# A change to a kernel

A Trainium2 kernel in raw Bass. Each change is traced through the code before it is run; then its result is given, and at the end why.

## The inputs

From the reference program:

~~~python
D_MODEL = 1024
BATCH = 1
SEQ = 512
DEPTH = 2
NSA_HEADS = 8
NSA_KV_HEADS = 2
NSA_GROUP = NSA_HEADS // NSA_KV_HEADS
HEAD_DIM = 64
ROPE_DIMS = HEAD_DIM // 4
ROPE_THETA = 500000.0
CMP_BLOCK = 32
CMP_STRIDE = 16
CMP_HIDDEN = 2 * HEAD_DIM
SLC_BLOCK = 64
SLC_TOPK = 16
WINDOW = 512
Q_BLOCK = 128
SLC_Q_CHUNK = 32
NSA_WIDTH = NSA_HEADS * HEAD_DIM
KV_WIDTH = NSA_KV_HEADS * HEAD_DIM
S5_WIDTH = 256
S5_GROUP_CH = 16
S5_GROUPS = S5_WIDTH // S5_GROUP_CH
S5_STATE = 64
N_BRANCHES = 2
N_EXPERT_GROUPS = 4
EXPERTS_PER_GROUP = 8
N_EXPERTS = N_EXPERT_GROUPS * EXPERTS_PER_GROUP
EXPERT_TOP_K = 2
EXPERT_FF = 512
MOE_BLOCK = 128
RMS_EPS = 1e-6
NEG_BIG = -1e30
IN_COLS = NSA_WIDTH + 6 * KV_WIDTH + 3 * NSA_HEADS + S5_WIDTH + N_BRANCHES * D_MODEL
kernel_name = 'hybrid_nsa_s5_hiermoe_trunk'
~~~

The reference program's inputs, by name, type and shape:

~~~text
x: float32 [1, 512, 1024]
positions: int32 [1, 512]
norm_mix: float32 [2, 1024]
norm_ffn: float32 [2, 1024]
w_in: float32 [2, 1024, 3608]
q_gain: float32 [2, 64]
k_gain: float32 [2, 64]
cmp_k_pos: float32 [2, 32, 64]
cmp_k_w1: float32 [2, 2048, 128]
cmp_k_w2: float32 [2, 128, 64]
cmp_v_pos: float32 [2, 32, 64]
cmp_v_w1: float32 [2, 2048, 128]
cmp_v_w2: float32 [2, 128, 64]
s5_a_re: float32 [2, 16, 64]
s5_a_im: float32 [2, 16, 64]
s5_log_dt: float32 [2, 16]
s5_b_re: float32 [2, 16, 64, 16]
s5_b_im: float32 [2, 16, 64, 16]
s5_c_re: float32 [2, 16, 16, 64]
s5_c_im: float32 [2, 16, 16, 64]
s5_d: float32 [2, 256]
s5_glu: float32 [2, 256, 512]
proj_nsa: float32 [2, 512, 1024]
proj_s5: float32 [2, 256, 1024]
w_out: float32 [2, 1024, 1024]
router_group: float32 [2, 1024, 4]
router_group_bias: float32 [2, 4]
router_expert: float32 [2, 1024, 32]
router_expert_bias: float32 [2, 32]
expert_gate: float32 [2, 32, 1024, 512]
expert_up: float32 [2, 32, 1024, 512]
expert_down: float32 [2, 32, 512, 1024]
~~~

## The kernel

This version passes the check below. Parts that the changes do not touch are left out, as marked.

~~~python
from contextlib import ExitStack
import numpy as np
import concourse.bass as bass
from concourse import mybir
F32 = mybir.dt.float32
I32 = mybir.dt.int32
ALU = mybir.AluOpType
ACT = mybir.ActivationFunctionType
AX = mybir.AxisListType
P = 128
D = 1024
S = 512
NT = S // P
KD = D // P
DEPTH = 2
HEADS = 8
KVH = 2
GRP = HEADS // KVH
DH = 64
HALF = 8
NCMP = 31
CSTR = 16
# ... lines 23 to 28 stand in the diff
CAP = 64
PAIRS = NE // 2
NR = 4 + NE
# ... lines 32 to 36 left out
TWO_PI = 2 * np.pi
# ... lines 38 to 42 left out
CHUNKS = ([("w_in", C_U, KD, CW), ("w_in", C_KC, KD, CW), ("w_in", C_Q, KD, CW), ("w_in", C_Q + CW, KD, CW),
           ("w_in", C_KS, KD, CW), ("w_in", C_KS + CW, KD, CW)]
          + [("w_in", C_GA + CW * j, KD, CW) for j in range(8)]
# ... lines 46 to 61 stand in the diff
UNITS = [(qt, j, br) for qt in range(NT) for j in range(KVH) for br in range(3)]
def key_tiles(unit):
    qt, j, br = unit
# ... lines 65 to 67 left out
def trunk(nc, a, out):
    with ExitStack() as ctx:
        def sb(name, shape, dt=F32):
            return ctx.enter_context(nc.sbuf_tensor(name, shape, dt))
        sems = []
        def sem(name, layer=True):
            s = ctx.enter_context(nc.semaphore(name))
            if layer:
                sems.append(s)
            return s
        x = sb("x", [P, NT, D])
        h = sb("h", [P, NT, D])
        hT = sb("hT", [P, KD, S])
# ... lines 81 to 85 left out
        def view(at_kb, *shape):
            n = int(np.prod(shape))
            v = arena[:, int(at_kb * KB):int(at_kb * KB) + n]
            names = "abcd"[:len(shape)]
            if len(shape) == 1:
                return v
            return v.rearrange(f"p ({' '.join(names)}) -> p {' '.join(names)}", **dict(zip(names, shape)))
        gate_w = [gate_a[:, :, :], view(0, KD, FF)]
        up_w = [view(16, KD, FF), view(32, KD, FF)]
        down_w = [view(48, KF, D), view(64, KF, D)]
        xrow = view(80, D)
        xg = view(88, KD, 2 * CAP)
        hid = view(97, FF)
        actT = view(84, KF, P)
        silu = view(86, FF)
        yslot = view(92, D)
        ytok = [view(4 * i, D) for i in range(2 * NT)]
        ring = [view(8 * i, KD * CW) for i in range(NRING)]
        gates = view(24, 16, S)
        qn = view(56, 2, 12 * DH)
        qT = view(62, GRP, S)
        kT = view(70, 2, S)
        k2 = view(74, 4, S)
        w1 = view(82, 2, 16, P)
        prob = view(74, 2, GRP, S)
        pT = view(90, 4, S)
# ... lines 112 to 124 stand in the diff
        sq = spare[:, 0:D]
# ... lines 126 to 133 stand in the diff
        w2 = view(109, 2, DH)
        rt = view(100, 8, NT, NE)
        member = view(104, NT, NE)
        lg = view(106, NT, NR)
        ident = sb("ident", [P, P])
        causal = sb("causal", [P, P])
        before = sb("before", [P, P])
# ... lines 141 to 158 left out
        k_gain = sb("k_gain", [P, DH])
        cpos = sb("cpos", [P, 2, CSTR])
        w_r = sb("w_r", [P, KD, NR])
# ... lines 162 to 170 stand in the diff
        hb = sb("hb", [P, 2])
        kcT = sb("kcT", [P, NCMP + 1])
        nmax = sb("nmax", [P, 2, GRP])
# ... lines 174 to 181 left out
        table = view(96, P + 1).bitcast(I32)
        slot_tok = view(96.75, 1).bitcast(I32)
        MAXR = S // CAP
        h_rows = nc.dram_tensor("h_rows", (S, D), F32, kind="Internal").ap()
        y_rows = nc.dram_tensor("y_rows", (PAIRS * P, D), F32, kind="Internal").ap()
        tab_rows = nc.dram_tensor("tab_rows", (P * MAXR * PAIRS, 1), I32, kind="Internal").ap()
        cnt = sb("cnt", [P, 10])
        rounds = sb("rounds", [P, 1], I32)
        bank = ctx.enter_context(nc.psum_tensor("bank", [P, 8, 512], F32))
# ... lines 191 to 200 left out
        s5_in = sem("s5_in")
# ... lines 202 to 206 left out
                norm[w, n] = sem(f"{w}_{n}")
        pj_done = sem("pj_done")
        pj_evac = sem("pj_evac")
# ... lines 210 to 223 stand in the diff
        qk_root = sem("qk_root")
        qk_ready = sem("qk_ready")
        kcn_ready = sem("kcn_ready")
# ... lines 227 to 268 left out
        w_round = sem("w_round")
        comb_step = sem("comb_step")
        y_tok = [sem(f"y_tok{i}") for i in range(2 * NT)]
# ... lines 272 to 278 stand in the diff
            if c < 14:
                return pj_done, GIDX[("gate", 2 * (c - 6) + 1)] + 1
            if c < 17:
# ... lines 282 to 290 left out
            def sync(self, n=None):
                self.eng.wait_ge(self.s, self.n if n is None else n)
            def do(self, ins):
                self(ins)
                self.sync()
        def wait_reg(eng, s, value):
            eng.wait_ge(s, value)
            eng.sem_inc(tick, 1)
# ... lines 299 to 301 left out
        def lay(name, l):
            ap = a[name]
            if len(ap.shape) == 2:
                return ap[bass.ds(l, 1), :].rearrange("o n -> (o n)")
            if len(ap.shape) == 3:
                return ap[bass.ds(l, 1), :, :].rearrange("o m n -> (o m) n")
            return ap[bass.ds(l, 1), :, :, :].rearrange("o g m n -> (o g) m n")
        block = ctx.enter_context(nc.Block())
        @block.gpsimd
        def _(pool):
# ... lines 312 to 335 left out
            with pool.Fori(0, DEPTH) as l:
# ... lines 337 to 376 left out
                pool.sem_inc(cleared, 1)
        @block.sync
        def _(sp):
            sp.dma_start(x[:, :, :], a["x"][0].rearrange("(t p) d -> p t d", p=P)).then_inc(x_in, 16)
            sp.wait_ge(dve_const, N_DVE_CONST)
# ... lines 382 to 386 left out
            with sp.Fori(0, DEPTH) as l:
                def small(s, dst, src):
                    sp.dma_start(dst, src, allow_slow_non_contiguous=True).then_inc(s, 16)
                def weights(c):
# ... lines 391 to 393 left out
                    dst = ring[c % NRING].rearrange("p (k n) -> p k n", k=k)
                    if name == "proj_nsa":
                        src = lay(name, l)[:, col:col + n].rearrange("(j g d) n -> j d g n", j=KVH, g=GRP)
                        for j in range(KVH):
                            for g in range(GRP):
                                sp.dma_start(dst[DH * j:DH * j + DH, g, :], src[j, :, g, :]).then_inc(ring_in[c % NRING], 16)
                    else:
                        src = lay(name, l)[:, col:col + n].rearrange("(k p) n -> p k n", p=P)
                        sp.dma_start(dst, src).then_inc(ring_in[c % NRING], 16)
                small(gain_in, g_mix[:, :], lay("norm_mix", l).rearrange("(k p) -> p k", p=P))
                small(gain_in, g_ffn[:, :], lay("norm_ffn", l).rearrange("(p k) -> p k", p=P))
                weights(0)
                for i, name in enumerate(("s5_a_re", "s5_a_im")):
                    small(s5_in, sa[:, i, :], lay(name, l).rearrange("(t g) n -> (g n) t", g=2))
                dts = lay("s5_log_dt", l).rearrange("(t g) -> g t", g=2)
                for g in range(2):
                    small(s5_in, sa[DH * g:DH * g + DH, 2, :], dts[g:g + 1, :].broadcast_to([DH, NST]))
                for i, name in enumerate(("s5_b_re", "s5_b_im")):
                    small(s5_in, sbm[:, i, :, :], lay(name, l).rearrange("(t g) n c -> (g n) t c", g=2))
                for i, name in enumerate(("s5_c_re", "s5_c_im")):
                    cv = lay(name, l).rearrange("(k j g) c n -> k j g c n", k=2, g=2)
                    for k in range(2):
                        for j in range(4):
# ... lines 417 to 423 stand in the diff
                        small(mix_in, w1[:, i, m:m + 8, :],
                              lay(f"cmp_{c}_w1", l).rearrange("(m p) n -> p m n", p=P)[:, m:m + 8, :])
                    small(mix_in, cpos[:, i, :], lay(f"cmp_{c}_pos", l).rearrange("(m e) d -> (e d) m", e=2))
                    small(mix_in, w2[:, i, :], lay(f"cmp_{c}_w2", l))
                small(mix_in, w_ng[:, :, :], lay("w_in", l)[:, C_G:C_G + 24].rearrange("(k p) n -> p k n", p=P))
                small(mix_in, q_gain[:, :], lay("q_gain", l).partition_broadcast(P))
                small(mix_in, k_gain[:, :], lay("k_gain", l).partition_broadcast(P))
                small(mix_in, w_r[:, :, 0:4], lay("router_group", l).rearrange("(p k) n -> p k n", p=P))
                small(mix_in, w_r[:, :, 4:NR], lay("router_expert", l).rearrange("(p k) n -> p k n", p=P))
                small(mix_in, b_r[:, 0:4], lay("router_group_bias", l).partition_broadcast(P))
                small(mix_in, b_r[:, 4:NR], lay("router_expert_bias", l).partition_broadcast(P))
                small(mix_in, w_glu, lay("s5_glu", l).rearrange("(k p) n -> p k n", p=P))
# ... lines 436 to 439 left out
                def load_pair(p, it):
                    for n in ("gate", "up", "down"):
                        for e in range(2):
                            row = (l * NE + p * 2 + e)
                            dst, free, landed = {"gate": (gate_w[e], gate_free, gate_in[e]),
                                                 "up": (up_w[e], up_free, up_in[e]),
                                                 "down": (down_w[e], down_free, down_in[e])}[n]
                            src = a["expert_" + n][bass.ds(row, 1), :, :].rearrange("o (p k) n -> p (o k) n", p=P)
                            if it is not None:
                                wait_reg(sp, free, it)
                            sp.dma_start(dst, src).then_inc(landed, 16)
# ... lines 451 to 465 left out
        def _(pe):
# ... lines 467 to 484 left out
            def group(g):
                i = GIDX[g]
                if i >= NBANK:
                    pe.wait_ge(pj_evac, i - NBANK + 1)
                b = bank[:, i % NBANK, :]
                kind = g[0]
# ... lines 491 to 508 left out
                elif kind == "hid":
                    pe.wait_ge(mix_in, N_MIX_IN)
                    pe.wait_ge(pj_evac, GIDX[("vc" if g[1] else "kc", 0)] + 1)
                    for hh in range(KVH):
                        src = k2[:, 2 * g[1] + hh, :]
# ... lines 514 to 517 left out
                elif kind == "cmp":
                    pe.wait_ge(pj_evac, GIDX[("hid", g[1])] + 1)
# ... lines 520 to 522 left out
                elif kind == "tq":
                    t = g[1]
                    pe.wait_ge(qk_ready, t + 1)
                    for k in range(GRP):
                        r = pe.transpose(b[:, P * k:P * k + P], qn[:, t % 2, P * k:P * k + P], ident[:, :])
                elif kind == "tk":
                    t = g[1]
                    for k in range(2):
                        r = pe.transpose(b[:, P * k:P * k + P], qn[:, t % 2, 512 + P * k:512 + P * k + P], ident[:, :])
                elif kind == "tkc":
                    pe.wait_ge(kcn_ready, 1)
                    r = pe.transpose(b[:, 0:NCMP], kcn[0:NCMP, :], ident[0:NCMP, 0:NCMP])
                elif kind == "z":
                    pe.wait_ge(gelu_done, 2)
                    m = g[1]
# ... lines 538 to 575 stand in the diff
                keys = kcT[:, 0:NCMP] if br == CMPB else kT[:, br - 1, 0:nk]
                for g in range(GRP):
                    if n:
                        pe.wait_ge(exp_done, GRP * (n - 1) + g + 1)
                    rows = slice(DH * j, DH * j + DH)
                    pe.matmul(bank[:, g, 0:nk], qT[rows, g, P * qt:P * qt + P], keys[rows, :], start=True, stop=False)
                    if br == CMPB:
                        r = pe.matmul(bank[:, g, 0:nk], ident[:, :], cmpmask[:, qt, 0:NCMP], start=False, stop=True)
                    else:
                        r = pe.matmul(bank[:, g, P * qt:nk], ident[:, :], causal[:, :], start=False, stop=True)
# ... lines 586 to 651 left out
            def experts():
# ... lines 653 to 668 left out
                with pe.Fori(0, nb) as b:
                    with pe.Fori(0, PAIRS) as p:
# ... lines 671 to 681 left out
                        for f in range(KF):
                            r = pe.transpose(bank[:, 6, P * f:P * f + P], hid[:, f:FF:KF], ident[:, :])
# ... lines 684 to 692 left out
            pe.wait_ge(pool_const, N_POOL)
            pe.wait_ge(dve_const, N_DVE_CONST)
            with pe.Fori(0, DEPTH) as l:
# ... lines 696 to 702 stand in the diff
                pe.wait_ge(pj_evac, len(GROUPS))
                scores(0)
                for n in range(len(UNITS)):
# ... lines 706 to 717 left out
        def _(act):
# ... lines 719 to 728 left out
            def evac(g):
                i = GIDX[g]
                act.wait_ge(pj_done, i + 1)
# ... lines 732 to 738 stand in the diff
                        rows = slice(DH * hh, DH * hh + DH)
                        act.activation(k2[0:DH, o + hh, :], b[rows, :], ACT.Copy)
                        r = act.activation(k2[DH:P, o + hh, 0:S - 1], b[rows, 1:S], ACT.Copy)
                elif kind == "tok":
                    r = act.activation(raw[:, g[2], CW * (g[1] - 2):CW * (g[1] - 1)], b[:, 0:CW], ACT.Copy)
                elif kind == "ng":
                    r = act.activation(gsig.rearrange("p t n -> p (t n)"), b[:, 0:24 * NT], ACT.Sigmoid)
                elif kind == "gate":
                    r = act.activation(gates[:, g[1], :], b, ACT.Sigmoid)
                elif kind == "hid":
                    act.activation(hb[:, g[1]:g[1] + 1], b[:, 2 * NCMP:2 * NCMP + 1], ACT.Copy).then_inc(act_chain, 1)
                    act.wait_ge(act_chain, g[1] + 1)
                    r = act.activation(gcmp[:, g[1], 0:2 * NCMP], b[:, 0:2 * NCMP], ACT.Gelu_apprx_tanh,
                                       bias=hb[:, g[1]:g[1] + 1])
                elif kind == "cmp":
                    r = act.activation((kcraw if g[1] == 0 else vcs)[0:NCMP, :], b[0:NCMP, 0:P], ACT.Copy)
                elif kind == "tq":
                    r = act.activation(qT[:, :, P * g[1]:P * g[1] + P], b.rearrange("p (g t) -> p g t", g=GRP), ACT.Copy)
                elif kind == "tk":
                    r = act.activation(kT[:, :, P * g[1]:P * g[1] + P],
                                       b[:, 0:2 * P].rearrange("p (g t) -> p g t", g=2), ACT.Copy)
# ... lines 760 to 766 left out
                r.then_inc(pj_evac, 1)
# ... lines 768 to 779 left out
            def evac_probs(n):
                qt, j, br = UNITS[n]
                w = NCMP if br == CMPB else P
                for kt in range(key_tiles(UNITS[n])):
# ... lines 784 to 789 left out
                    act.activation(pT[0:w, c % 4, :], bank[0:w, 4, :], ACT.Copy).then_inc(evac_act, 1)
                if br == WIN:
                    act.wait_ge(pv_done, first_tr(n + 1))
                    rows = slice(DH * j, DH * j + DH)
                    act.activation(oT[rows, :, P * qt:P * qt + P],
                                   bank[rows, 6 + (n // 3) % 2, :].rearrange("p (g t) -> p g t", g=GRP), ACT.Copy)\
# ... lines 796 to 800 left out
            with act.Fori(0, DEPTH) as l:
                sums("mix")
                act.wait_ge(s5_in, N_S5_IN)
                act.activation(s5v[:, 0, :], sa[:, 2, :], ACT.Exp).then_inc(s5_dt, 1)
                act.wait_ge(s5_ang, 1)
                act.activation(s5v[:, 4, :], s5v[:, 1, :], ACT.Exp).then_inc(s5_trig, 1)
                act.wait_ge(s5_ang, 3)
# ... lines 808 to 818 stand in the diff
                        act.activation(qstat[:, 2, :], qstat[:, 1, :], ACT.Sqrt).then_inc(qk_root, 1)
                exps(0)
                for n in range(len(UNITS)):
# ... lines 822 to 832 left out
                nb = act.value_load(rounds[0:1, 0:1], min_val=1, max_val=S // CAP)
                act.sem_inc(y_ready, 1)
                act.sem_inc(y_out, 16)
                with act.Fori(0, nb) as b:
                    wait_reg(act, combined, b + 1)
                    with act.Fori(0, PAIRS) as p:
# ... lines 839 to 842 left out
                        act.activation(actT.rearrange("p a b -> p (a b)"), bank[:, 6, :], ACT.Copy).then_inc(at_ready, 1)
# ... lines 844 to 846 left out
                        act.activation(yslot[:, 512:1024], bank[:, 5, :], ACT.Copy).then_inc(y_ready, 1)
                        dst = y_rows.rearrange("(i p) d -> i p d", p=P)[bass.ds(p, 1), :, :].rearrange("o p d -> (o p) d")
                        wait_reg(act, y_ready, it + 2)
                        act.dma_start(dst, yslot).then_inc(y_out, 16)
                close_layer(act, l)
        @block.vector
        def _(dve):
            TT, TS, STT = dve.tensor_tensor, dve.tensor_scalar, dve.scalar_tensor_tensor
            def bc(ap, n):
                shape = list(ap.shape)
                return ap.unsqueeze(len(shape)).broadcast_to(shape + [n])
            def mid(ap, n):
                p, m = ap.shape
                return ap.unsqueeze(1).broadcast_to([p, n, m])
            def reduce_angle(link, src, k, sin_in, cos_in, last):
                link.do(TS(k, src, 1.0 / TWO_PI, ROUND, ALU.mult, ALU.add))
                link.do(TS(k, k, ROUND, None, ALU.subtract))
                link.do(STT(sin_in, k, -PI_1, src, ALU.mult, ALU.add))
                link.do(STT(sin_in, k, -PI_2, sin_in, ALU.mult, ALU.add))
                link.do(STT(sin_in, k, -PI_3, sin_in, ALU.mult, ALU.add))
                link.do(TS(cos_in, sin_in, np.pi / 2, None, ALU.add))
                link.do(TS(k, cos_in, float(np.pi), TWO_PI, ALU.is_gt, ALU.mult))
# ... lines 869 to 875 stand in the diff
            for i in range(HALF):
                m = dve.memset(invf[:, i:i + 1], float(inv[i]))
            m.then_inc(dve_const, 1)
# ... lines 879 to 889 left out
            dve.wait_ge(dve_const, N_DVE_CONST)
# ... lines 891 to 893 left out
            link0.do(TT(ang[:, :, :], bc(posf[:, :], HALF), mid(invf[:, :], 5), ALU.mult))
# ... lines 895 to 897 left out
            with dve.Fori(0, DEPTH) as l:
                link = Chain(dve, dve_chain)
                do = link.do
                def normalise(which, gain):
                    dve.wait_ge(norm[which, "sums"], NT)
                    TS(stat[:, 1, :], stat[:, 0, :], 1.0 / D, EPS, ALU.mult, ALU.add).then_inc(norm[which, "mean"], 1)
                    dve.wait_ge(norm[which, "root"], 1)
                    do(dve.reciprocal(stat[:, 0, :], stat[:, 2, :]))
                    for t in range(NT):
                        src = x[:, t, :]
                        if which == "ffn":
                            src = src.rearrange("p (q k) -> p k q", k=KD)
                        TS(h[:, t, :].rearrange("p (k q) -> p k q", k=KD) if which == "ffn" else h[:, t, :],
                           src, stat[:, 0, t:t + 1], None, ALU.mult).then_inc(norm[which, "h"], 1)
                    dve.wait_ge(gain_in, 32)
                    for i in range(2 * NT):
                        t, q = i // 2, i % 2
                        dve.wait_ge(norm[which, "tr"], i + 1)
                        TT(hT[:, 4 * q:4 * q + 4, P * t:P * t + P], bank[:, i % 4, :].rearrange("p (k t) -> p k t", k=4),
                           bc(gain[:, 4 * q:4 * q + 4], P), ALU.mult).then_inc(norm[which, "hT"], 1)
                normalise("mix", g_mix)
                v = lambda i: s5v[:, i, :]
                DT, LD, SIN, COSI, MAG, SN, CS, LRE, T0, T1, T2, DEN, FRE, FIM, ANG, KK = range(16)
                dve.wait_ge(s5_in, N_S5_IN)
                do(TS(v(LRE), sa[:, 0, :], -1e-4, None, ALU.min))
                dve.wait_ge(s5_dt, 1)
                TT(v(LD), v(LRE), v(DT), ALU.mult).then_inc(s5_ang, 1)
# ... lines 925 to 943 stand in the diff
                for i, (f, m) in enumerate(((FRE, 0), (FIM, 1), (FRE, 1), (FIM, 0))):
                    do(TT(bbt[:, i, :, :], bc(v(f), SCH), sbm[:, m, :, :], ALU.mult))
# ... lines 946 to 1005 stand in the diff
                        do(TT(sq[:, :], raw[:, t, :], raw[:, t, :], ALU.mult))
                        do(dve.tensor_reduce(qstat[:, 0, 16 * t:16 * t + 16],
# ... lines 1008 to 1011 left out
                    TS(qstat[:, 1, :], qstat[:, 0, :], 1.0 / DH, EPS, ALU.mult, ALU.add).then_inc(qk_mean, 1)
                def rope(X, n, rows, col):
                    x1, x2 = X[:, :, 0:HALF], X[:, :, HALF:2 * HALF]
                    c, s = mid(cost[rows, col, :], n), mid(sint[rows, col, :], n)
                    for i, (u, w) in enumerate(((x1, c), (x2, s), (x2, c), (x1, s))):
                        link(TT(rtmp[rows, i, 0:n, :], u, w, ALU.mult))
                    link.sync()
                    r1 = TT(x1, rtmp[rows, 0, 0:n, :], rtmp[rows, 1, 0:n, :], ALU.subtract)
                    r2 = TT(x2, rtmp[rows, 2, 0:n, :], rtmp[rows, 3, 0:n, :], ALU.add)
                    return r1, r2
                def norm_qk(t):
                    if t >= 2:
                        dve.wait_ge(pj_done, GIDX[("tk", t - 2)] + 1)
# ... lines 1025 to 1027 left out
                    for hh in range(2):
                        link(TT(Q.rearrange("p (g h d) -> p h g d", g=GRP, h=2)[:, hh],
                                raw[:, t, 256 * hh:256 * hh + 256].rearrange("p (g d) -> p g d", d=DH),
                                bc(r[:, 4 * hh:4 * hh + 4], DH), ALU.mult))
                        link(TT(K[:, P * hh:P * hh + P].rearrange("p (g d) -> p g d", d=DH),
                                raw[:, t, 512 + 256 * hh:640 + 256 * hh].rearrange("p (g d) -> p g d", d=DH),
                                bc(r[:, 8 + 4 * hh:10 + 4 * hh], DH), ALU.mult))
                    link.sync()
                    Q3 = Q.rearrange("p (g d) -> p g d", d=DH)
                    K3 = K.rearrange("p (g d) -> p g d", d=DH)
                    link(TT(Q3, Q3, mid(q_gain[:, :], 8), ALU.mult))
                    do(TT(K3, K3, mid(k_gain[:, :], 4), ALU.mult))
# ... lines 1040 to 1054 stand in the diff
                for t in range(NT):
                    norm_qk(t)
                K3 = kcn[0:NCMP, :].rearrange("p (g d) -> p g d", d=DH)
                do(TT(K3, kcraw[0:NCMP, :].rearrange("p (g d) -> p g d", d=DH), bc(qstat[0:NCMP, 0, 64:66], DH), ALU.mult))
                do(TT(K3, K3, mid(k_gain[0:NCMP, :], 2), ALU.mult))
                r1, r2 = rope(K3, 2, slice(0, NCMP), NT)
                link(r1)
                r2.then_inc(kcn_ready, 1)
                dve.wait_ge(pj_evac, GIDX[("z", 3)] + 1)
                for m in range(2):
                    TT(sT[:, m, :], zval[:, m, :], zsig[:, m, :], ALU.mult).then_inc(sT_ready, 1)
                def maxima(n):
                    qt, j, br = UNITS[n]
                    nk = NCMP if br == CMPB else P * (qt + 1)
                    for g in range(GRP):
                        dve.wait_ge(score_done, GRP * n + g + 1)
                        do(dve.tensor_reduce(nmax[:, n % 2, g:g + 1], bank[:, g, 0:nk], AX.X, ALU.max))
                        TS(nbias[:, n % 2, g:g + 1], nmax[:, n % 2, g:g + 1], -SCALE, None, ALU.mult)\
                            .then_inc(max_ready, 1)
                def weigh(n):
# ... lines 1075 to 1083 left out
                    for g in range(GRP):
                        pr = prob[:, n % 2, g, 0:nk]
                        TS(pr, pr, s[:, g:g + 1], None, ALU.mult).then_inc(p_ready, 1)
# ... lines 1087 to 1128 left out
                TT(R(6, 4), gl, bc(V(0), 4), ALU.subtract).then_inc(r_exp_in, 1)
# ... lines 1130 to 1145 left out
                TT(V(6), V(3), V(2), ALU.subtract).then_inc(r_exp_in, 1)
# ... lines 1147 to 1178 left out
                dve.sem_inc(xg_ready, 1)
                dve.sem_inc(combined, 1)
# ... lines 1181 to 1183 left out
                def gain_rows(q):
                    TT(xg[:, 4 * q:4 * q + 4, :], bank[:, q, :].rearrange("p (k c) -> p k c", k=4),
                       bc(g_ffn[:, 4 * q:4 * q + 4], P), ALU.mult).then_inc(xg_ready, 1)
# ... lines 1187 to 1189 left out
                with dve.Fori(0, nb) as b:
                    with dve.Fori(0, PAIRS) as p:
# ... lines 1192 to 1194 left out
                        TT(hid, silu, bank[:, 3, :], ALU.mult).then_inc(act_ready, 1)
# ... lines 1196 to 1208 left out
                    TS(place[:, ROUND_, :, :], place[:, ROUND_, :, :], 1.0, None, ALU.subtract).then_inc(w_round, 1)
                    wait_reg(dve, comb_step, b * 8 + 8)
                    wait_reg(dve, w_round, b * 2 + 2)
                    dve.sem_inc(combined, 1)
# ... lines 1213 to 1234 left out
~~~

## The check

Each version is built for the chip and then run in the instruction-level simulator with its race detector on. The run must end, and the outputs must be finite and agree with the reference within bounds. A version can fail by a data race, a semaphore race, a deadlock, NaN or inf, wrong values, a read of memory that it has not written, or a refusal by the build. The simulator fills memory that was never written with NaN and refuses most reads of bytes that still belong to an earlier tile.

## Change 1, to the kernel above

~~~diff
--- before.py
+++ after.py
@@ -23,6 +23,9 @@
 CBLK = 32
 NST = 8
 SCH = 16
+S5L = 4
+S5J = S // S5L
+CH = 2 * SCH
 NE = 32
 FF = 512
 KF = FF // P
@@ -46,16 +49,14 @@
           + [("proj_s5", 0, 2, D), ("proj_nsa", 0, 4, 512), ("proj_nsa", 512, 4, 512)]
           + [("w_out", CW * j, KD, CW) for j in range(4)])
 NRING = 3
-SEQ = [("u", 0), ("u", 1), ("s5t", 0), ("bu", 0), ("kc", 0), ("vc", 0), ("bu", 1), ("hid", 0), ("hid", 1)]
-SEQ += [("tok", 2, t) for t in range(NT)] + [("y", 0), ("bu", 2)]
-SEQ += [("tok", 3, t) for t in range(NT)] + [("cmp", 0), ("cmp", 1), ("y", 1), ("bu", 3)]
-SEQ += [("tok", 4, t) for t in range(NT)] + [("y", 2), ("bu", 4)]
-SEQ += [("tok", 5, t) for t in range(NT)] + [("ng", 0), ("y", 3), ("bu", 5)]
-SEQ += [("gate", 0), ("gate", 1), ("gate", 2), ("y", 4), ("bu", 6), ("gate", 3), ("gate", 4), ("gate", 5), ("y", 5), ("bu", 7)]
-SEQ += [("gate", 6), ("gate", 7), ("gate", 8), ("y", 6), ("gate", 9), ("gate", 10), ("gate", 11), ("y", 7)]
-SEQ += [("gate", i) for i in range(12, 16)] + [("z", m) for m in range(4)]
+SEQ = [("u", 0), ("u", 1), ("s5c", 0), ("kc", 0), ("vc", 0), ("hid", 0), ("hid", 1), ("s5l", 0)]
+SEQ += [("tok", 2, t) for t in range(NT)] + [("s5k", 0)]
+SEQ += [("tok", 3, t) for t in range(NT)] + [("cmp", 0), ("cmp", 1)]
+SEQ += [("tok", 4, t) for t in range(NT)] + [("tok", 5, t) for t in range(NT)] + [("ng", 0), ("s5v", 0)]
+SEQ += [("gate", i) for i in range(6)] + [("s5y", 0)]
+SEQ += [("gate", i) for i in range(6, 16)] + [("z", m) for m in range(4)]
 SEQ += [x for t in range(NT) for x in (("tq", t), ("tk", t))] + [("tkc", 0)]
-GROUPS = [s for s in SEQ if s[0] not in ("s5t", "bu", "y")]
+GROUPS = [s for s in SEQ if s[0][:2] != "s5"]
 GIDX = {g: i for i, g in enumerate(GROUPS)}
 NBANK = 4
 CMPB, SLC, WIN = range(3)
@@ -112,13 +113,16 @@
         zval = view(74, 2, S)
         zsig = view(78, 2, S)
         oT = view(98, GRP, S)
-        s5out = view(98, 2, 2, S)
-        uT = view(110, 2, S)
-        sT = uT
+        lb = view(98, 2, NST, S5L, CH)
+        s5x = view(98, 2, NST, S5J)
+        s5in = view(24, 2, NST, P)
+        s5out = view(32, 2, NST, S5L, CH)
+        s5w = [view(40 + 4 * i, NST, S5J) for i in range(4)]
+        us5 = view(110, NST, S5J)
+        sT = view(110, 2, S)
         kcraw, kcn, vcs = (view(106 + i / 2, P) for i in range(3))
         gcmp = view(107.5, 2, 64)
-        PAD = 256
-        scanbuf = view(114, 4, PAD + S)
+        rot_c, rot_s, decay = (view(114 + 4 * i, NST, S5J) for i in range(3))
         gT = view(126, 2, S)
         junk = view(126, D)
         spare = gate_a[:, :, :].rearrange("p k n -> p (k n)")
@@ -126,8 +130,9 @@
         w_glu = spare[:, D:2 * D].rearrange("p (k n) -> p k n", k=2)
         bbt = spare[:, 2 * D:2 * D + 512].rearrange("p (i t c) -> p i t c", i=4, t=NST)
         sbm = spare[:, 2 * D + 512:2 * D + 768].rearrange("p (i t c) -> p i t c", i=2, t=NST)
-        bT, cT = (spare[:, 2 * D + 768 + 512 * i:2 * D + 1280 + 512 * i].rearrange("p (i k n) -> p i k n", i=2, k=2)
-                  for i in range(2))
+        toep = spare[:, 0:D].rearrange("p (t i c) -> p t i c", t=NST, i=S5L)
+        cT = spare[:, 2 * D + 768:2 * D + 1280].rearrange("p (i k n) -> p i k n", i=2, k=2)
+        dmat = spare[:, 2 * D + 1280:2 * D + 1536].rearrange("p (t c) -> p t c", t=NST)
         rtmp = spare[:, 2 * D:2 * D + 384].rearrange("p (i g d) -> p i g d", i=4, g=12)
         gsig = spare[:, 3840:3840 + 24 * NT].rearrange("p (t n) -> p t n", t=NT)
         w_ng = view(108, KD, 24)
@@ -162,9 +167,10 @@
         b_r = sb("b_r", [P, NR])
         sa = sb("sa", [P, 3, NST])
         scm = sb("scm", [P, 2, 2, P])
-        sd = sb("sd", [P, 2])
+        sd = sb("sd", [P, NST])
         s5v = sb("s5v", [P, 24, NST])
-        pw = sb("pw", [P, 9, 3, NST])
+        pw = sb("pw", [P, 3, NST, S5L + 1])
+        turnv = sb("turnv", [P, 2, 8, NST])
         bbw = sb("bbw", [P, 2, NST, 2 * SCH])
         stat = sb("stat", [P, 3, 4])
         qstat = sb("qstat", [P, 3, 66])
@@ -210,14 +216,14 @@
         s5_dt = sem("s5_dt")
         s5_ang = sem("s5_ang")
         s5_trig = sem("s5_trig")
-        bb_ready = sem("bb_ready")
+        lb_ready = sem("lb_ready")
         s5_tr = sem("s5_tr")
         s5_mat = sem("s5_mat")
-        bu_done = sem("bu_done")
-        bu_copied = sem("bu_copied")
-        scan_done = sem("scan_done")
+        taps_done = sem("taps_done")
+        taps_ready = sem("taps_ready")
+        chunk_done = sem("chunk_done")
+        states_ready = sem("states_ready")
         y_done = sem("y_done")
-        ypre_ready = sem("ypre_ready")
         gelu_done = sem("gelu_done")
         sT_ready = sem("sT_ready")
         qk_mean = sem("qk_mean")
@@ -272,7 +278,7 @@
         act_chain = sem("act_chain")
         dve_chain = sem("dve_chain")
         N_POOL = 13
-        N_DVE_CONST = 9
+        N_DVE_CONST = 8
         def last_use(c):
             if c < 6:
                 return pj_done, GIDX[[("u", 1), ("vc", 0)][c] if c < 2 else ("tok", c, NT - 1)] + 1
@@ -417,7 +423,7 @@
                             for g in range(2):
                                 r = 32 * j + SCH * g
                                 small(s5_in, scm[r:r + SCH, i, k, DH * g:DH * g + DH], cv[k, j, g])
-                small(s5_in, sd[:, :], lay("s5_d", l).rearrange("(k p) -> p k", p=P))
+                small(s5_in, sd[0:CH, :], lay("s5_d", l).rearrange("(t c) -> c t", c=CH))
                 weights(1)
                 for i, c in enumerate("kv"):
                     for m in range(0, CSTR, 8):
@@ -538,38 +544,50 @@
                     r = mm(b, [(w_glu[:, k, P * m:P * m + P], gT[:, k, :]) for k in range(2)])
                 r.then_inc(pj_done, 1)
             def s5_step(g):
-                kind, t = g
-                if kind == "s5t":
-                    pe.wait_ge(bb_ready, 4)
+                kind = g[0]
+                if kind == "s5c":
                     pe.wait_ge(s5_in, N_S5_IN)
                     for i in range(2):
                         for k in range(2):
                             c = P * (2 * i + k)
-                            pe.transpose(bank[:, 4, c:c + P],
-                                         bbw[:, i, 4 * k:4 * k + 4, :].rearrange("p a b -> p (a b)"), ident[:, :])
+                            r = pe.transpose(bank[:, 4, c:c + P], scm[:, i, k, :], ident[:, :])
+                    r.then_inc(s5_tr, 1)
+                elif kind == "s5l":
+                    pe.wait_ge(lb_ready, 1)
+                    pe.wait_ge(s5_mat, 2)
                     for i in range(2):
                         for k in range(2):
-                            c = P * (2 * i + k)
-                            r = pe.transpose(bank[:, 5, c:c + P], scm[:, i, k, :], ident[:, :])
-                    r.then_inc(s5_tr, 1)
-                    return
-                k, r0 = t // 4, 32 * (t % 4)
-                if kind == "bu":
-                    if t == 0:
-                        pe.wait_ge(s5_mat, 3)
-                        pe.wait_ge(pj_evac, 2)
-                    else:
-                        pe.wait_ge(bu_copied, t)
+                            for j in range(4):
+                                r = pe.transpose(bank[:, 4 + 2 * i + k, P * j:P * j + P],
+                                                 lb[:, i, 4 * k + j, :, :].rearrange("p a b -> p (a b)"), ident[:, :])
+                            r.then_inc(s5_tr, 1)
+                elif kind == "s5k":
+                    pe.wait_ge(s5_mat, 3)
+                    for t in range(NST):
+                        for i in range(2):
+                            r = pe.matmul(bank[:, 4, CH * t:CH * t + CH],
+                                          lb[:, i, t, :, :].rearrange("p a b -> p (a b)"),
+                                          cT[:, i, t // 4, CH * (t % 4):CH * (t % 4) + CH], start=(i == 0), stop=(i == 1))
+                    r.then_inc(taps_done, 1)
+                elif kind == "s5v":
+                    pe.wait_ge(s5_mat, 6)
+                    pe.wait_ge(taps_ready, 10)
+                    pe.wait_ge(pj_evac, GIDX[("u", 1)] + 1)
                     for i in range(2):
-                        r = pe.matmul(bank[:, 4 + i, :], bT[r0:r0 + 32, i, k, :], uT[r0:r0 + 32, k, :],
-                                      start=True, stop=True, tile_position=(r0, 0))
-                    r.then_inc(bu_done, 1)
+                        for t in range(NST):
+                            r = pe.matmul(bank[:, 4 + 2 * i + t // 4, P * (t % 4):P * (t % 4) + P], s5in[:, i, t, :],
+                                          us5[:, t, :], start=True, stop=True)
+                    r.then_inc(chunk_done, 1)
                 else:
-                    pe.wait_ge(scan_done, t + 1)
-                    for i in range(2):
-                        r = pe.matmul(bank[r0:r0 + 32, 6 + k, :], cT[:, i, k, r0:r0 + 32], s5out[:, t % 2, i, :],
-                                      start=(i == 0), stop=(i == 1))
-                    r.then_inc(y_done, 1)
+                    pe.wait_ge(states_ready, 2)
+                    for t in range(NST):
+                        dst = bank[:, 4 + t // 4, P * (t % 4):P * (t % 4) + P]
+                        pe.matmul(dst, toep[:, t, :, :].rearrange("p a b -> p (a b)"), us5[:, t, :], start=True, stop=False)
+                        for i in range(2):
+                            r = pe.matmul(dst, s5out[:, i, t, :, :].rearrange("p a b -> p (a b)"), s5x[:, i, t, :],
+                                          start=False, stop=(i == 1))
+                        if t % 4 == 3:
+                            r.then_inc(y_done, 1)
             def scores(n):
                 qt, j, br = UNITS[n]
                 nk = NCMP if br == CMPB else P * (qt + 1)
@@ -696,7 +714,7 @@
                 turn("mix")
                 pe.wait_ge(norm["mix", "hT"], 8)
                 for g in SEQ:
-                    if g[0] in ("s5t", "bu", "y"):
+                    if g[0][:2] == "s5":
                         s5_step(g)
                     else:
                         group(g)
@@ -732,7 +750,10 @@
                 b = bank[:, i % NBANK, :]
                 kind = g[0]
                 if kind == "u":
-                    r = act.activation(uT[:, g[1], :], b, ACT.Copy)
+                    for j in range(4):
+                        for i in range(S5L):
+                            r = act.activation(us5[CH * (S5L - 1 - i):CH * (S5L - i), 4 * g[1] + j, :],
+                                               b[CH * j:CH * j + CH, i:S:S5L], ACT.Copy)
                 elif kind in ("kc", "vc"):
                     o = 2 * (kind == "vc")
                     for hh in range(KVH):
@@ -808,11 +829,19 @@
                 act.activation(s5v[:, 5, :], s5v[:, 2, :], ACT.Sin).then_inc(s5_trig, 1)
                 act.activation(s5v[:, 6, :], s5v[:, 3, :], ACT.Sin).then_inc(s5_trig, 1)
                 act.wait_ge(norm["mix", "tr"], 8)
-                for g in GROUPS:
-                    if g == ("z", 0):
-                        for k in range(2):
-                            act.wait_ge(ypre_ready, k + 1)
-                            act.activation(gT[:, k, :], gT[:, k, :], ACT.Gelu_apprx_tanh).then_inc(gelu_done, 1)
+                for g in SEQ:
+                    if g[0] == "s5y":
+                        for t in range(NST):
+                            k, j = t // 4, t % 4
+                            if j == 0:
+                                act.wait_ge(y_done, k + 1)
+                            for i in range(S5L):
+                                r = act.activation(gT[CH * j:CH * j + CH, k, i:S:S5L],
+                                                   bank[CH * i:CH * i + CH, 4 + k, P * j:P * j + P], ACT.Gelu_apprx_tanh)
+                            if j == 3:
+                                r.then_inc(gelu_done, 1)
+                    if g[0][:2] == "s5":
+                        continue
                     evac(g)
                     if g == ("gate", 3):
                         act.wait_ge(qk_mean, 1)
@@ -869,7 +898,7 @@
                 link.do(TT(cos_in, cos_in, k, ALU.subtract))
                 TS(cos_in, cos_in, PI_MAX, -PI_MAX, ALU.min, ALU.max).then_inc(last, 1)
                 TS(sin_in, sin_in, PI_MAX, -PI_MAX, ALU.min, ALU.max).then_inc(last, 1)
-            for tile in (scm[:, :, :, :], bbw[:, :, :, :], scanbuf):
+            for tile in (scm[:, :, :, :], bbw[:, :, :, :]):
                 dve.memset(tile, 0.0).then_inc(dve_const, 1)
             dve.memset(pos_i[:, :], 0).then_inc(dve_const, 1)
             inv = (np.float32(500000.0) ** (-np.arange(0, 16, 2, dtype=np.float32) / np.float32(16)))
@@ -925,19 +954,19 @@
                 do(TT(v(ANG), sa[:, 1, :], v(DT), ALU.mult))
                 reduce_angle(link, v(ANG), v(KK), v(SIN), v(COSI), s5_ang)
                 dve.wait_ge(s5_trig, 3)
-                pre, pim, nim = (lambda k: pw[:, k, 0, :]), (lambda k: pw[:, k, 1, :]), (lambda k: pw[:, k, 2, :])
-                do(TT(pre(0), v(MAG), v(CS), ALU.mult))
-                do(TT(pim(0), v(MAG), v(SN), ALU.mult))
+                pr, pi, pn = pw[:, 0], pw[:, 1], pw[:, 2]
+                do(TT(pr[:, :, 1], v(MAG), v(CS), ALU.mult))
+                do(TT(pi[:, :, 1], v(MAG), v(SN), ALU.mult))
                 do(TT(v(T0), v(LRE), v(LRE), ALU.mult))
                 do(TT(v(T1), sa[:, 1, :], sa[:, 1, :], ALU.mult))
                 do(TT(v(DEN), v(T0), v(T1), ALU.add))
                 do(dve.reciprocal(v(DEN), v(DEN)))
-                do(TS(v(T2), pre(0), 1.0, None, ALU.subtract))
+                do(TS(v(T2), pr[:, :, 1], 1.0, None, ALU.subtract))
                 do(TT(v(T0), v(T2), v(LRE), ALU.mult))
-                do(TT(v(T1), pim(0), sa[:, 1, :], ALU.mult))
+                do(TT(v(T1), pi[:, :, 1], sa[:, 1, :], ALU.mult))
                 do(TT(v(T0), v(T0), v(T1), ALU.add))
                 do(TT(v(FRE), v(T0), v(DEN), ALU.mult))
-                do(TT(v(T0), pim(0), v(LRE), ALU.mult))
+                do(TT(v(T0), pi[:, :, 1], v(LRE), ALU.mult))
                 do(TT(v(T1), v(T2), sa[:, 1, :], ALU.mult))
                 do(TT(v(T0), v(T0), v(T1), ALU.subtract))
                 do(TT(v(FIM), v(T0), v(DEN), ALU.mult))
@@ -946,60 +975,117 @@
                 for i, op in ((0, ALU.subtract), (1, ALU.add)):
                     for g in range(2):
                         rows = slice(DH * g, DH * g + DH)
-                        TT(bbw[rows, i, :, SCH * g:SCH * g + SCH], bbt[rows, 2 * i, :, :], bbt[rows, 2 * i + 1, :, :],
-                           op).then_inc(bb_ready, 1)
+                        link(TT(bbw[rows, i, :, SCH * g:SCH * g + SCH], bbt[rows, 2 * i, :, :], bbt[rows, 2 * i + 1, :, :], op))
+                link.sync()
+                def spread(ap, n):
+                    p, m, q = ap.shape
+                    return ap.unsqueeze(2).broadcast_to([p, m, n, q])
+                def complex_product(dst_re, dst_im, a_re, a_im, b_re, b_im, tmp):
+                    link(TT(tmp[0], a_re, b_re, ALU.mult))
+                    link(TT(tmp[1], a_im, b_im, ALU.mult))
+                    link(TT(tmp[2], a_re, b_im, ALU.mult))
+                    n = link(TT(tmp[3], a_im, b_re, ALU.mult))
+                    link.sync(n)
+                    r = TT(dst_re, tmp[0], tmp[1], ALU.subtract)
+                    return r, lambda: TT(dst_im, tmp[2], tmp[3], ALU.add)
+                do(TT(v(T0), pr[:, :, 1], pr[:, :, 1], ALU.mult))
+                do(TT(v(T1), pi[:, :, 1], pi[:, :, 1], ALU.mult))
+                do(TT(pr[:, :, 2], v(T0), v(T1), ALU.subtract))
+                do(TT(v(T2), pr[:, :, 1], pi[:, :, 1], ALU.mult))
+                do(TS(pi[:, :, 2], v(T2), 2.0, None, ALU.mult))
+                small_tmp = [s5v[:, 16 + 2 * i:18 + 2 * i, :].rearrange("p a b -> p (a b)").rearrange("p (a b) -> p a b", b=2)
+                             for i in range(4)]
+                r, r2 = complex_product(pr[:, :, 3:5], pi[:, :, 3:5], pr[:, :, 1:3], pi[:, :, 1:3],
+                                        bc(pr[:, :, 2], 2), bc(pi[:, :, 2], 2), small_tmp)
+                link(r)
+                do(r2())
+                do(TS(pn[:, :, 1:5], pi[:, :, 1:5], -1.0, None, ALU.mult))
+                wide = [w.rearrange("p t j -> p (t j)").rearrange("p (t i c) -> p t i c", t=NST, i=S5L) for w in s5w]
+                cut3 = [w[:, :, 0:S5L - 1, :] for w in wide]
+                link(dve.tensor_copy(lb[:, :, :, 0, :], bbw[:, :, :, :]))
+                r, r2 = complex_product(lb[:, 0, :, 1:S5L, :], lb[:, 1, :, 1:S5L, :],
+                                        spread(bbw[:, 0], S5L - 1), spread(bbw[:, 1], S5L - 1),
+                                        bc(pr[:, :, 1:S5L], CH), bc(pi[:, :, 1:S5L], CH), cut3)
+                link(r)
+                do(r2())
+                dve.sem_inc(lb_ready, 1)
                 dve.wait_ge(s5_tr, 1)
-                dve.tensor_copy(bT[:, :, :, :].rearrange("p a b c -> p (a b c)"), bank[:, 4, :]).then_inc(s5_mat, 1)
-                dve.tensor_copy(cT[:, 0, :, :].rearrange("p b c -> p (b c)"), bank[:, 5, 0:2 * P]).then_inc(s5_mat, 1)
-                TS(cT[:, 1, :, :].rearrange("p b c -> p (b c)"), bank[:, 5, 2 * P:4 * P], -1.0, None, ALU.mult)\
+                dve.tensor_copy(cT[:, 0, :, :].rearrange("p b c -> p (b c)"), bank[:, 4, 0:2 * P]).then_inc(s5_mat, 1)
+                TS(cT[:, 1, :, :].rearrange("p b c -> p (b c)"), bank[:, 4, 2 * P:4 * P], -1.0, None, ALU.mult)\
                     .then_inc(s5_mat, 1)
-                for k in range(9):
-                    do(TS(nim(k), pim(k), -1.0, None, ALU.mult))
-                    if k < 8:
-                        do(TT(v(T0), pre(k), pre(k), ALU.mult))
-                        do(TT(v(T1), pim(k), pim(k), ALU.mult))
-                        do(TT(pre(k + 1), v(T0), v(T1), ALU.subtract))
-                        do(TT(v(T2), pre(k), pim(k), ALU.mult))
-                        do(TS(pim(k + 1), v(T2), 2.0, None, ALU.mult))
-                def scan(T):
-                    A = [scanbuf[:, 0, :], scanbuf[:, 1, :]]
-                    B = [scanbuf[:, 2, :], scanbuf[:, 3, :]]
-                    if T:
-                        dve.wait_ge(scan_done, T)
-                    dve.wait_ge(bu_done, T + 1)
-                    for i in range(2):
-                        r = dve.tensor_copy(A[i][:, PAD:PAD + S], bank[:, 4 + i, :])
-                        if i == 0:
-                            last = [link(r), 0]
-                        else:
-                            r.then_inc(bu_copied, 1)
-                    for k in range(9):
-                        sh = 1 << k
-                        src = A if k % 2 == 0 else B
-                        ar, ai, ni = (pw[:, k, i, T:T + 1] for i in range(3))
-                        cur = [s[:, PAD:PAD + S] for s in src]
-                        old = [s[:, PAD - sh:PAD + S - sh] for s in src]
-                        if k == 8:
-                            dst = [s5out[:, T % 2, i, :] for i in range(2)]
-                            if T >= 2:
-                                dve.wait_ge(y_done, T - 1)
-                        else:
-                            dst = [s[:, PAD:PAD + S] for s in (B if k % 2 == 0 else A)]
-                        if k == 0:
-                            dve.wait_ge(bu_copied, T + 1)
-                        else:
-                            link.sync(last[1])
-                        n0 = link(STT(dst[0], old[0], ar, cur[0], ALU.mult, ALU.add))
-                        n1 = link(STT(dst[1], old[1], ar, cur[1], ALU.mult, ALU.add))
-                        link.sync(n0)
-                        r = STT(dst[0], old[1], ni, dst[0], ALU.mult, ALU.add)
-                        last[0] = link(r)
-                        link.sync(n1)
-                        r = STT(dst[1], old[0], ai, dst[1], ALU.mult, ALU.add)
-                        if k == 8:
-                            r.then_inc(scan_done, 1)
-                        else:
-                            last[1] = link(r)
+                dve.wait_ge(s5_mat, 2)
+                c_re, c_im = (spread(cT[:, i].rearrange("p k (j c) -> p (k j) c", c=CH), S5L) for i in range(2))
+                for i, (x1, x2) in enumerate(((pr, pi), (pn, pr))):
+                    link(TT(wide[0], c_re, bc(x1[:, :, 1:5], CH), ALU.mult))
+                    do(TT(wide[1], c_im, bc(x2[:, :, 1:5], CH), ALU.mult))
+                    do(TT(s5out[:, i], wide[0], wide[1], ALU.add))
+                link(dve.memset(toep, 0.0))
+                link(TT(dmat[0:CH], ident[0:CH, 0:CH].unsqueeze(1).broadcast_to([CH, NST, CH]), bc(sd[0:CH, :], CH), ALU.mult))
+                for i in range(2):
+                    for k in range(2):
+                        dve.wait_ge(s5_tr, 2 + 2 * i + k)
+                        dve.tensor_copy(s5in[:, i, 4 * k:4 * k + 4, :].rearrange("p t n -> p (t n)"), bank[:, 4 + 2 * i + k, :])\
+                           .then_inc(s5_mat, 1)
+                do(TT(v(T0), v(MAG), v(MAG), ALU.mult))
+                do(TT(v(T0), v(T0), v(T0), ALU.mult))
+                link(dve.tensor_copy(decay[:, :, 1:S5J], bc(v(T0), S5J - 1)))
+                link(dve.memset(decay[:, :, 0:1], 0.0))
+                link(dve.memset(rot_c[:, :, 0:1], 1.0))
+                link(dve.memset(rot_s[:, :, 0:1], 0.0))
+                tc, ts = (lambda k: turnv[:, 0, k, :]), (lambda k: turnv[:, 1, k, :])
+                do(TT(v(T1), v(CS), v(CS), ALU.mult))
+                do(TT(v(T2), v(SN), v(SN), ALU.mult))
+                do(TT(v(T1), v(T1), v(T2), ALU.add))
+                do(TS(v(T1), v(T1), -0.5, 1.5, ALU.mult, ALU.add))
+                link(TT(tc(0), v(CS), v(T1), ALU.mult))
+                do(TT(ts(0), v(SN), v(T1), ALU.mult))
+                def double(k, src):
+                    link(TT(v(T1), ts(src), ts(src), ALU.mult))
+                    do(STT(ts(k), tc(src), 2.0, ts(src), ALU.mult, ALU.mult))
+                    do(TS(tc(k), v(T1), -2.0, 1.0, ALU.mult, ALU.add))
+                double(7, 0)
+                double(0, 7)
+                for k in range(7):
+                    m = 1 << k
+                    tmp = [w[:, :, 0:m] for w in s5w]
+                    r, r2 = complex_product(rot_c[:, :, m:2 * m], rot_s[:, :, m:2 * m], rot_c[:, :, 0:m], rot_s[:, :, 0:m],
+                                            bc(tc(k), m), bc(ts(k), m), tmp)
+                    link(r)
+                    do(r2())
+                    if k < 6:
+                        double(k + 1, k)
+                dve.wait_ge(taps_done, 1)
+                for i in range(S5L):
+                    for b in range(i, S5L):
+                        d = b - i
+                        dst = toep[CH * (S5L - 1 - i):CH * (S5L - i), :, b, :]
+                        src = bank[CH * d:CH * d + CH, 4, 0:NST * CH].rearrange("p (t c) -> p t c", t=NST)
+                        r = TT(dst, src, dmat[0:CH], ALU.add) if d == 0 else dve.tensor_copy(dst, src)
+                        r.then_inc(taps_ready, 1)
+                def chunk_scan():
+                    dve.wait_ge(chunk_done, 1)
+                    w = [x.rearrange("p t j -> p (t j)") for x in s5w]
+                    vr, vi = (bank[:, 4 + 2 * i:6 + 2 * i, :].rearrange("p b n -> p (b n)") for i in range(2))
+                    rc, rs_ = (x.rearrange("p t j -> p (t j)") for x in (rot_c, rot_s))
+                    dec = decay.rearrange("p t j -> p (t j)")
+                    link(TT(w[0], vr, rc, ALU.mult))
+                    link(TT(w[1], vi, rs_, ALU.mult))
+                    link(TT(w[2], vi, rc, ALU.mult))
+                    do(TT(w[3], vr, rs_, ALU.mult))
+                    link(TT(w[0], w[0], w[1], ALU.add))
+                    do(TT(w[2], w[2], w[3], ALU.subtract))
+                    link(dve.tensor_tensor_scan(w[1], dec, w[0], 0.0, ALU.mult, ALU.add))
+                    do(dve.tensor_tensor_scan(w[3], dec, w[2], 0.0, ALU.mult, ALU.add))
+                    link(dve.memset(s5x[:, :, :, 0:1], 0.0))
+                    link(TT(w[0], w[1], rc, ALU.mult))
+                    link(TT(w[2], w[3], rs_, ALU.mult))
+                    link.sync()
+                    n = S5J - 1
+                    TT(s5x[:, 0, :, 1:S5J], s5w[0][:, :, 0:n], s5w[2][:, :, 0:n], ALU.subtract).then_inc(states_ready, 1)
+                    dve.wait_ge(states_ready, 1)
+                    link(TT(w[0], w[3], rc, ALU.mult))
+                    do(TT(w[2], w[1], rs_, ALU.mult))
+                    TT(s5x[:, 1, :, 1:S5J], s5w[0][:, :, 0:n], s5w[2][:, :, 0:n], ALU.add).then_inc(states_ready, 1)
                 def sums_qk():
                     dve.wait_ge(pj_evac, GIDX[("ng", 0)] + 1)
                     for t in range(NT):
@@ -1040,15 +1126,9 @@
                     r1, r2 = rope(qn[:, t % 2, :].rearrange("p (g d) -> p g d", d=DH), 12, slice(0, P), t)
                     link(r1)
                     r2.then_inc(qk_ready, 1)
-                for T in range(6):
-                    scan(T)
+                chunk_scan()
+                dve.wait_ge(y_done, 2)
                 sums_qk()
-                for T in range(6, NST):
-                    scan(T)
-                for k in range(2):
-                    dve.wait_ge(y_done, 4 * k + 4)
-                    STT(gT[:, k, :], uT[:, k, :], sd[:, k:k + 1], bank[:, 6 + k, :], ALU.mult, ALU.add)\
-                        .then_inc(ypre_ready, 1)
                 dve.wait_ge(qk_root, 1)
                 do(dve.reciprocal(qstat[:, 0, :], qstat[:, 2, :]))
                 dve.wait_ge(mix_in, N_MIX_IN)
~~~

### Trace

1. The diff, hunk by hunk.
 - Constants: S5L=4, S5J=128, CH=32.
 - SEQ: "s5t/bu/y" become s5c, s5l, s5k, s5v, s5y. GROUPS filters on the prefix "s5".
 - Arena: lb and s5x at 98, s5in at 24, s5out at 32, s5w at 40..56, us5 and sT at 110, rot_c/rot_s/decay at 114..126.
 - Spare: toep at 0:D, cT kept at its old second place (now the first two names re-cut), dmat at 2D+1280.
 - sd, pw and turnv shapes; semaphores lb_ready, taps_*, chunk_done, states_ready; N_DVE_CONST 8.
 - sd DMA, PE s5_step, ACT u evacuation and Gelu, and the DVE S5 code, including removal of scan and ypre.

2. GROUPS order. Without the s5 entries both lists give u0 u1 kc vc hid0 hid1 tok2 tok3 cmp0 cmp1 tok4 tok5 ng gate0..15 z tq/tk tkc. GIDX, last_use and the bank rotation therefore keep their values.

3. Arena bytes. A ring slot of 2048 floats occupies 8 KB, so one unit is 256 floats. lb and s5x each have 2048 floats, 98..106, and end where kcraw starts. us5 has 1024 floats, 110..114. The three rotation views are 4 KB each and fill 114..126, exactly the old scanbuf. In spare, cT is 2816..3328 and dmat 3328..3584, below gsig at 3840. The `sb` growth is 38 floats a partition, and the total cannot be formed.

4. Overlap with gates: `gates = view(24, 16, S)` puts gate i at 24+2i KB. Gates 0..3 lie on s5in, 4..7 on s5out, 8..15 on s5w. SEQ issues gate 0..5 before s5y, which reads s5out. Does the evacuation of gate 4 overwrite s5out[:,0] at 32..34 KB first? ACT runs `evac(("gate",3))` and then `act.wait_ge(qk_mean, 1)`. DVE gives qk_mean in sums_qk, behind `dve.wait_ge(y_done, 2)`, and the second y_done comes from the last matmul of t=7. So gate 4 is written after every s5y read. Gates 8 and up follow the same wait, after the last s5w access.

5. Gates 0..3 over s5in: the PE issues s5v before gate 0, and ACT waits for gate 0's pj_done. The Trainium skill states on its TensorE page that matmuls start and complete in program order, so the s5v reads are finished.

6. Does that ordering make a deadlock? PE needs gate 4 and 5 issued before s5y. They wait for the evacuations of gate 0 and 1, which ACT performs before it stops after gate 3. s5y waits states_ready 2 from chunk_scan, which needs chunk_done from s5v, earlier on the PE queue. sums_qk needs pj_evac of ng, also earlier. Then qk_mean releases ACT, which reaches the Gelu after gate 5; z waits gelu_done 2. No cycle.

7. The earlier waits. s5c gives s5_tr 1; DVE copies cT (s5_mat 1, 2). s5l waits lb_ready 1 and s5_mat 2, and DVE reaches both without s5l. It gives s5_tr 2..5, and DVE waits `2 + 2 * i + k`, that is 2, 3, 4, 5, raising s5_mat to 6. s5k waits s5_mat 3. Taps number 4+3+2+1 = 10, matching `taps_ready, 10`. All close.

8. PSUM. s5l overwrites bank 4 after s5_mat 2, when both cT reads are finished. s5k writes bank 4 after the copy of (0,0), while DVE may read banks 5..7, which are other banks. s5v waits s5_mat 6 and taps_ready 10. s5y writes banks 4 and 5 after states_ready 2, and the last DVE read of vr is closed by `do(TT(w[3], vr, rs_, ...))`. ACT reads them after y_done, and the score phase waits for all evacuations, z included, so after gelu_done. In s5k and s5y each start=True clears bits of a whole bank, but the previous group there is already complete, so no sum is lost.

9. s5x over lb: the last lb reader is s5k; DVE has waited taps_done and chunk_done before it writes s5x. sq over toep: sums_qk stands behind y_done 2. sT over us5: written after z, later still.

10. Values, layout. us5 row 32·(3−i)+c holds time 4j+i. s5in row 32·d+c holds A^d B, so d=3−i: the end-of-chunk state. For toep, the s5k row 32·d+c_in and column 32t+c_out goes to rows 32·(3−i), output position b=i+d. d=0 adds dmat, which is s5_d for channel 32t+c, replacing the removed ypre. Output row 32·b+c of block t is read from bank 4+k column P·j into gT[32j+c, k, b::4], with t=4k+j. Consistent.

11. Values, carries. pr and pi hold powers 1..4: 2 by squaring, 3:5 from 1:3 times 2. cT[:,1] is −C_im, so s5out[0]=C_re·pr − C_im·pi and s5out[1]=−(C_re·pi + C_im·pr), the real part of C·A^(b+1)·x. decay is MAG^4, with column 0 zero, which restarts each t in the 1024-long scan. `double(7, 0)` then `double(0, 7)` gives 4θ; seven doublings fill columns 1, 2..3, up to 64..127. The input is turned by −4θj, scanned and turned back, then shifted by one chunk, with s5x column 0 zero. The recurrence agrees with the previous one.

12. DVE read-after-write. The Trainium skill says on its VectorE page that the DRAIN after every DVE op does not make such a read safe. The memset of toep and dmat are links, closed by the next `do` before the tap writes. In chunk_scan the last w[0] rewrite stands behind `dve.wait_ge(states_ready, 1)`. In `double`, T1 is read only after the `do` on ts(k). No gap.

13. Operand legality. Broadcast operands such as `spread(...)` have three free dimensions, [8, 4, 32], while the DVE scalar page names three 3-D patterns. Each TT takes at most one PSUM input, as the PSUM page requires: vr with rc, src with dmat. SBUF pairs start in the same quadrant; dmat, ident and sd all start at 0. Partition shifts occur only between input and output, at multiples of 32.

14. First reads. scm and bbw are still memset; removing scanbuf leaves 2+1+... increments, one less, hence N_DVE_CONST 8. us5 is covered in all four row blocks and eight t. small_tmp uses s5v rows 16..23, written by the products first. sd rows 0..31 are loaded by one DMA, as before, so the s5_in count stands.

15. Where raw lies, and what gates the first gate_a load, stand in omitted lines; the printed lines give no conflict. The riskiest access is the evacuation of gate 4 over s5out before s5y in SEQ, closed by the qk_mean wait and `dve.wait_ge(y_done, 2)`. No fault is found; the forecast is a pass.

Verdict before the run: it passes the check (chance of passing: 83 in 100).

### Result

The version passed the check. It also gave the right result on a Trainium2 chip.

## Why change 1 passed

A near version failed with a data race:

~~~text
PsumBankConflict: PSUM bank conflict (core 0): PE WRITE(bank) and the earlier DVE READ(bank) both use PSUM bank 4, partitions 0-31, and nothing orders them: the earlier instruction is DVE instruction #168 and engine PE is only synchronized with DVE instructions through #166.
Prior Instruction I-3465 : DVE TensorScalarPtr out=[dt.float32@gate_a_set+3072:[[4096, 128], [1, 256]]] in=[dt.float32@bank_set+2304:[[4096, 128], [1, 256]], -1] op0=AluOpType.mult reverse0=False op1=AluOpType.bypass reverse1=False apply_transpose=False is_tensor_scalar_addr=False is_scalar_tensor_tensor=False is_tensor_tensor_scan=False negate_second_output=False  update:S[s5_mat]++1
[cut]
~~~

From that version to this one:

~~~diff
--- before.py
+++ after.py
@@ -555,4 +555,5 @@
                 elif kind == "s5l":
                     pe.wait_ge(lb_ready, 1)
+                    pe.wait_ge(s5_mat, 2)
                     for i in range(2):
                         for k in range(2):
@@ -562,5 +563,5 @@
                             r.then_inc(s5_tr, 1)
                 elif kind == "s5k":
-                    pe.wait_ge(s5_mat, 2)
+                    pe.wait_ge(s5_mat, 3)
                     for t in range(NST):
                         for i in range(2):
@@ -570,5 +571,5 @@
                     r.then_inc(taps_done, 1)
                 elif kind == "s5v":
-                    pe.wait_ge(s5_mat, 5)
+                    pe.wait_ge(s5_mat, 6)
                     pe.wait_ge(taps_ready, 10)
                     pe.wait_ge(pj_evac, GIDX[("u", 1)] + 1)
~~~

The easiest place to break is PSUM bank 4. In "s5c" the PE puts the transposed `scm` there, and DVE copies it into `cT` with two instructions. The PE's "s5l" then transposes `lb` into the same bank.

`dve.sem_inc(lb_ready, 1)` stands before those DVE reads, so `lb_ready` proves nothing about them. `pe.wait_ge(s5_mat, 2)` does, because each read raises `s5_mat` by one.

The near version lacked that wait. Its message names the second read: output at 3072 is `cT[:, 1]` (2816 + 256), and input at 2304 is bank 4 (2048) plus 256. The PE was synchronized only through DVE #166, before #168. The PE write is not named; it is likely the first "s5l" transposes.

The other two thresholds were also one increment low. With 2, "s5k" could write bank 4 before the third increment, from the `s5in` copy out of that bank. With 5, the sixth, from the last `s5in` copy out of bank 7, was not counted, but "s5v" also waits `taps_ready` 10, and DVE raises that only after this copy in its queue, so this threshold alone opened no race. No run shows these two separately.

The rule comes from the message, and the PSUM page agrees: engines sharing a bank and quadrant need ordering. No chip run of the near version is shown.

The trace in hindsight. Step 8 decided it: "s5l overwrites bank 4 after s5_mat 2, when both cT reads are finished", with step 7's count of two `cT` increments and four `s5in` increments, 6 in all. Step 8 also closes "s5k" over the (0,0) copy, and "s5v" through `s5_mat` 6 and `taps_ready` 10.

One false step. Step 1 says "cT kept at its old second place"; `cT` moved from 3328..3840 to 2816..3328, the place `bT` had. Step 3 has the right range.

Step 15's "riskiest access", gate 4 over `s5out`, is soundly closed but is not where the near version failed. Step 15 leaves `raw` and the first `gate_a` load to omitted lines; the pass shows no conflict there in the simulator, and the chip result was right.

To carry over. When one PSUM bank passes from PE to DVE and back to PE, check that the PE's next write waits on an increment that proves the last DVE read of that bank finished, not on one issued earlier. When a producer is added to a counted semaphore, recount every later threshold.
